# A change to a kernel

A Trainium2 kernel in raw Bass. Each change is traced through the code before it is run; then its result is given, and at the end why.

## The inputs

From the reference program:

~~~python
D_MODEL = 2048
BATCH = 1
SEQ = 256
DEPTH = 1
HEAD_DIM = 128
ATTN_WIDTH = 3 * D_MODEL // 4
N_ATTN_HEADS = ATTN_WIDTH // HEAD_DIM
ATTN_GROUPS = ((128, 1), (512, 4), (2048, 16))
N_GROUPS = len(ATTN_GROUPS)
HEADS_PER_GROUP = N_ATTN_HEADS // N_GROUPS
ATTN_OUT_WIDTH = HEADS_PER_GROUP * HEAD_DIM
BAND = 128
ROPE_THETA = 10000.0
POOL_WIDTH = D_MODEL // 4
POOL_WINDOWS = (2, 4, 8, 16)
POOL_GROUP = POOL_WIDTH // len(POOL_WINDOWS)
IN_WIDTH = 3 * ATTN_WIDTH + POOL_WIDTH + 2 * D_MODEL
PEER_HEADS = 8
PEER_QUERY_DIM = 256
PEER_HALF = PEER_QUERY_DIM // 2
PEER_N_KEYS = 128
PEER_N_EXPERTS = PEER_N_KEYS * PEER_N_KEYS
PEER_TOPK = 16
PEER_CHUNK = 128
EPS = 1e-6
CTX_LEN = 256
GRID_W = 64
DA_HEADS = 8
DA_HALF = HEAD_DIM // 2
MLA_HEADS = 8
MLA_NOPE = 128
MLA_ROPE = 64
MLA_V = 128
Q_RANK = 384
KV_RANK = 256
ROPE_DIM = 64
ROPE_BASE = 10000.0
D_FF = 5632
CONV_W = 3
N_MOD = 6
Q_BLOCK = 128
DA_WIDTH = DA_HEADS * HEAD_DIM
MLA_WIDTH = MLA_HEADS * MLA_V
def setup_inputs(seed=0):
    out = dict(first_inputs(seed))
    for name, value in second_inputs(seed + 1).items():
        if name != "x":
            out[name + "_2"] = value
    return out
def setup_inputs(seed=0):
    import zlib
    import numpy as np
    out = dict(_drawn_inputs(seed))
    spreads = {}
    factors = {'ada_b': 3.513,
     'norm1_g': 8.0,
     'pool_scale': 3.372,
     'norm2_g': 6.858,
     'final_g': 2.877,
     'norm1_w_2': 7.817,
     'q_norm_w_2': 8.0,
     'kv_norm_w_2': 8.0,
     'w_uq_2': 3.122,
     'lambda_q1_2': 4.538,
     'lambda_q2_2': 8.0,
     'lambda_k2_2': 8.0,
     'subln_w_2': 17.28,
     'norm2_w_2': 3.768,
     'conv_b_2': 8.0}
    for name, (base, spread) in spreads.items():
        noise = np.random.default_rng([zlib.crc32(name.encode()), seed]).standard_normal(out[name].shape)
        drawn = base * np.exp(spread * noise) if base else spread * noise
        out[name] = jnp.asarray(drawn.astype(out[name].dtype))
    for name, factor in factors.items():
        out[name] = (out[name] * factor).astype(out[name].dtype)
    return out
~~~

## The kernel

This version passes the check below. Parts that the changes do not touch are left out, as marked.

~~~python
from contextlib import ExitStack
import numpy as np
import concourse.bass as bass
from concourse import mybir
ALU = mybir.AluOpType
ACT = mybir.ActivationFunctionType
AX = mybir.AxisListType.X
F32 = mybir.dt.float32
F32R = mybir.dt.float32r
U32 = mybir.dt.uint32
BF16 = mybir.dt.bfloat16
P = 128
T = 256
D = 2048
KC = D // P
# ... lines 16 to 22 left out
POOLS = (2, 4, 8, 16)
# ... lines 24 to 40 left out
FF = 5632 // P
RING = 4
BANKS = 4
U = 8
PIECES = 4
# ... lines 46 to 52 stand in the diff
TILES = {}
_t = 0
for _name, _n in (("qk", 24), ("v", 12), ("gate", 36), ("branch", 8), ("wo", 16), ("wq", 16),
                  ("ahead", 16), ("first", 16), ("peer", 224), ("in2", 30), ("uq", 4), ("ukv", 2), ("wo2", 16), ("up", 88), ("down", 64)):
    TILES[_name] = _t
    _t += _n
OUTS = {}
_t = 0
for _name, _n in (("qk", 24), ("v", 12), ("gate", 40), ("branch", 32), ("wo", 16), ("wq", 16),
                  ("ahead", 16), ("first", 16), ("peer", 224), ("q2", 8), ("c2", 6), ("k2", 8), ("v2", 8), ("uq", 16), ("ukv", 16),
                  ("wo2", 16), ("up", 88), ("down", 16), ("end", 0)):
    OUTS[_name] = _t
# ... lines 65 to 92 left out
NORMS = (("a1", KC, T, D, True), ("kv", 2, TA, 2 * P, False), ("q", 3, T, 3 * P, False))
NORM_AT = {n[0]: i for i, n in enumerate(NORMS)}
RUN = {"b1": 0, "a2": 1, "ctx": 2, "b2": 3, "f2": 4}
# ... lines 96 to 105 left out
class Chain:
    def __init__(self, eng, sem):
        self.eng, self.sem, self.n, self.turn = eng, sem, 0, None
# ... lines 109 to 111 left out
    def sync(self):
        if self.turn is None:
# ... lines 114 to 123 left out
    def leave(self, turns):
        base, _, per = self.turn
        assert self.n == per, (self.n, per)
        self.n, self.turn = base + per * turns, None
def build_program(nc, A, out):
    with ExitStack() as ctx:
        def sb(name, shape, dt=F32):
            return ctx.enter_context(nc.sbuf_tensor(name, shape, dt))
        def sem(name):
            return ctx.enter_context(nc.semaphore(name))
        hT = sb("hT", [P, KC, T])
        ring = sb("ring", [P, RING, D])
        const = sb("const", [P, N_CONST])
        vec = sb("vec", [P, N_VEC])
        mod1 = sb("mod1", [P, 96])
# ... lines 139 to 146 left out
        ada = sb("ada", [P, 2, D])
        cb = sb("cb", [P, 2, D])
        arena_at = nc.lookup_mloc("arena").addr
        assert nc.lookup_mloc("ada").addr == arena_at + 105 * 1024
        assert nc.lookup_mloc("cb").addr == arena_at + 121 * 1024
        ring_low = nc.alloc_sbuf_tensor_at("ring_low", [P, RING, D], F32R, offset=nc.lookup_mloc("ring").addr)[:]
# ... lines 153 to 156 left out
        def room(kb, *shape, dt=F32):
            n = int(np.prod(shape))
            at = int(kb * 256)
            assert at + n <= 105 * 256, (kb, shape)
            v = arena[:, at:at + n]
            if dt is not F32:
                v = v.bitcast(dt)
            if len(shape) == 2:
                return v.rearrange("p (a b) -> p a b", a=shape[0])
            if len(shape) == 3:
                return v.rearrange("p (a b c) -> p a b c", a=shape[0], b=shape[1])
            return v
# ... lines 169 to 171 left out
            return vec[:, VEC[name][0]:VEC[name][1]]
        ada0 = [room(16 + 8 * j, D) for j in range(4)]
        X = room(0, KC, T)
        qk = room(16, 24, T)
# ... lines 176 to 181 stand in the diff
        cbt = cb[:, 1, :]
        rope_a = cbt[:, 0:512].rearrange("p (a b) -> p a b", a=2)
        rope_b = cbt[:, 512:1024].rearrange("p (a b) -> p a b", a=2)
        sc1 = cbt[:, 0:768].rearrange("p (a b) -> p a b", a=3)
# ... lines 186 to 195 left out
        cand = cb[:, 0, 0:EH * NCAND].rearrange("p (h i) -> p h i", h=EH)
        halves = cb[:, 1, :].bitcast(BF16).rearrange("p (a h j k) -> p a h j k", a=2, h=EH, j=TOPK)
# ... lines 198 to 203 left out
        stage = [cb[:, 1, :].rearrange("p (c t) -> p c t", t=BLK), room(72, P, BLK)]
        G0 = [room(64, NBLK // 2, 16 * BLK), cb[:, 0, :].rearrange("p (b f) -> p b f", b=NBLK // 2)]
        XF = ada[:, :, :].rearrange("p a (b c) -> p (a b) c", c=T)
        held = room(32, 16, T)
        FL, FH = split_room("first_low", 32, 16, T), split_room("first_high", 48, 16, T)
        junk_wo = room(72, D)
# ... lines 210 to 226 left out
        junk = ps[:, 4:8, :].rearrange("p a b -> p (a b)")
# ... lines 228 to 241 left out
        spare2 = cb[:, 1, 64:]
# ... lines 243 to 247 left out
        mix = cb[:, :, :].rearrange("p a (b c) -> p (a b) c", c=T)
        adaf = ada[:, :, :].rearrange("p a b -> p (a b)")
# ... lines 250 to 277 left out
                    return None, i * (per // 4) + (OUTS["down"] + n)
                return i * (11 * per // 4) + (3 + USED["down"] + 11 * n + (p - 6 if p >= 7 else p - 5)), None
            if j == PIECES - 1:
                return None, i * per + (OUTS[stage_name] + u - 1)
            return i * (3 * per) + (USED[stage_name] + 3 * u + j - 2), None
# ... lines 283 to 289 stand in the diff
        const_in = sem("const_in")
        tables_in = sem("tables_in")
        keys_in = sem("keys_in")
        c2_in = sem("c2_in")
        ctx_in = sem("ctx_in")
# ... lines 295 to 370 left out
        def _(sp):
            def load(slot, src, made, n=D):
                if made is not None:
                    sp.wait_ge(acc_full, made)
                sp.dma_start(ring[:, slot % RING, 0:n], src).then_inc(w_slot[slot % RING], 16)
            sp.dma_start(cb[:, 0, :], A["c"]).then_inc(c_in, 16)
            def rows(k):
                for j in range(2):
# ... lines 379 to 381 left out
                    sp.dma_start(ada0[r % 4], A["ada"][16 * j + k]).then_inc(a0_slot[r % 4], 16)
            rows(0)
            sp.dma_start(hT[:], A["x"]).then_inc(x_in, 16)
            sp.dma_start(cst("ones"), A["const"][:, CONST["ones"][0]:]).then_inc(const_in, 16)
            sp.dma_start(vec[:], A["vec"]).then_inc(const_in, 16)
            rows(1)
            for k in range(KC):
                load(k, A["w_in"][k], None if k < RING else k + 1 - RING)
                if k + 2 < KC:
                    rows(k + 2)
            sp.dma_start(const[:, 0:CONST["ones"][0]], A["const"][:, 0:CONST["ones"][0]]).then_inc(tables_in, 16)
            sp.dma_start(mixw, A["pool_mix"]).then_inc(tables_in, 16)
            with sp.Fori(0, (72 - WIDE_QK) // RING) as i:
                for u in range(RING):
                    load(u, A["w_in"][i * RING + (WIDE_QK + u)], i * RING + (WIDE_QK + u + 1 - RING))
            for t in range(8):
                load(t, A["w_branch"][t], 72 - RING + t + 1 if t < RING else OUTS["branch"] + 4 * (t - RING + 1))
            for name, src in (("wo", A["w_out"]), ("wq", A["peer_wq"])):
# ... lines 400 to 404 left out
            for name, src in (("ahead", A["peer_down"]), ("first", A["peer_up"])):
# ... lines 406 to 408 left out
            with sp.Fori(0, TURNS) as i:
                for u in range(32):
                    src = A["peer_down"] if u < 16 else A["peer_up"]
                    load(u, src[i * 16 + (16 + u % 16)], i * 32 + (first + u))
            first = OUTS["q2"] + 1 - RING
            with sp.Fori(0, 3) as i:
                for u in range(U):
                    load(u, A["w_in_2"][i * U + u], i * U + (first + u))
            for u in range(24, 30):
                load(u, A["w_in_2"][u], first + u)
            for t in range(4):
                load(TILES["uq"] + t, A["w_uq_2"][t], first + 30 + t, 12 * P)
            for t in range(2):
                load(TILES["ukv"] + t, A["w_ukv_2"][t], OUTS["uq"] + 4 * (t + 1))
            for t in range(16):
                load(TILES["wo2"] + t, A["w_o_2"][t],
# ... lines 425 to 427 left out
            with sp.Fori(0, 88 // RING) as i:
                for u in range(RING):
                    load(u, A["w_up_2"][i * RING + u], i * RING + (first + u))
            for u in range(RING):
                load(u, A["w_down_2"][u], first + 88 + u, 11 * P)
            with sp.Fori(0, KC - 1) as i:
                for u in range(RING):
                    if u < 3:
                        sp.wait_ge(piece_used, i * 11 + (PIECES - 1 + USED["down"] + 3 * u + 3))
                    load(u, A["w_down_2"][i * 4 + (4 + u)], None if u < 3 else i + (OUTS["down"] + 1), 11 * P)
# ... lines 438 to 440 left out
            sp.wait_ge(out_done, 64)
        @block.gpsimd
        def _(pool_e):
            def ada_load(tile, slot, src):
# ... lines 445 to 453 stand in the diff
            pool_e.dma_start(cb[:, 1, :], A["c_ctx_2"]).then_inc(c2_in, 16)
            for u in range(12):
                ada_load(64 + u, u % 2, A["ada"][96 + u])
            pool_e.wait_ge(acc_full, OUTS["wq"])
            pool_e.dma_start(keys, A["keys"]).then_inc(keys_in, 16)
            for n in range(NBLK):
                pool_e.wait_ge(g_copied, OHB + OHB * (n + 1))
                pool_e.dma_start(G0[n // 8][:, n % 8, :], stage[n % 2][:, 0:16, :].rearrange("p c t -> p (c t)"))\
                    .then_inc(g0_in[n % 2], 16)
                pool_e.dma_start(gates_dram[1:, :, n, :].rearrange("g p f -> p g f"),
                                 stage[n % 2][:, 16:, :].rearrange("p (g c) t -> p g (c t)", g=TURNS))\
                    .then_inc(g_stored[n % 2], 16)
            pool_e.wait_ge(at_ready, 16 + TWO)
            for j in range(2):
                pool_e.wait_ge(g_stored[j], 16 * NBLK // 2)
            pool_e.dma_start(cb[:, 0, :], A["c_2"]).then_inc(c2_in, 16)
            pool_e.dma_start(cb[:, 1, :], A["c_ctx_2"]).then_inc(c2_in, 16)
            pool_e.dma_start(G, gates_dram[1]).then_inc(g_in, 16)
            def turn_loads(i, last=False):
                for u in range(12):
                    ada_load(i * 12 + (76 + u), u % 2, A["ada"][i * 12 + (108 + u)])
                    if u == 7 and not last:
                        pool_e.wait_ge(at_ready, i * 16 + (32 + TWO))
                        pool_e.dma_start(G, gates_dram[i + 2]).then_inc(g_in, 16)
            with pool_e.Fori(0, TURNS - 1) as i:
                turn_loads(i)
            turn_loads(TURNS - 1, last=True)
            pool_e.wait_ge(acc_full, OUTS["peer"] + 32 * (TURNS - 1) + 16)
            pool_e.dma_start(ctxT, A["ctx"]).then_inc(ctx_in, 16)
        @block.scalar
        def _(act):
# ... lines 485 to 487 left out
            def norm(name, src, sqd, dst, shift=None, cols=T, high_to=None, also_high=None):
# ... lines 489 to 494 left out
                if shift is not None:
                    for k in range(n):
                        act.wait_ge(scaled, before(name, "scaled") + k + 1)
                        act_fn(dst[:, k, :] if high_to is None else high_to[:, k, :], dst[:, k, :], ACT.Identity,
                               bias=shift[:, k:k + 1]).then_inc(shifted, 1)
                if also_high is not None:
# ... lines 501 to 511 left out
            def shift_high(name, z, x, xh, gain, shift, blocks=range(4)):
                at = KC * RUN[name]
                for b in blocks:
                    act.wait_ge(unit_ready, at // 4 + b + 1)
# ... lines 516 to 518 left out
                    act.wait_ge(x_ready, at + 4 * b + 4)
                    act_fn(xh[:, 4 * b:4 * b + 4, :], x[:, 4 * b:4 * b + 4, :], ACT.Copy).then_inc(xh_ready, 1)
            def high(parts, stage_name, i, per, u, slot, n=PIECES * PB, pieces=PIECES, fresh=False):
                for j in range(pieces):
# ... lines 523 to 526 left out
                    elif full is None:
                        act.wait_ge(piece_used, used)
                    else:
                        act.wait_ge(acc_full, full)
                    m = (pieces * u + j) % DEEP
                    act_fn(parts[:, m, 0:w], ring[:, slot, j * PB * P:j * PB * P + w], ACT.Copy)\
# ... lines 533 to 536 left out
            act_fn(cb[:, 0, :], cb[:, 0, :], ACT.Silu).then_inc(c_silu, 1)
# ... lines 538 to 543 left out
            def x_chunk(k):
                act.wait_ge(a0_used, 2 * k + 2)
                ch.tick(act_fn(coef[:, k:k + 1], mod1[:, 16 + k:17 + k], ACT.Identity, scale=vc("norm1_g")[:, k:k + 1],
                               bias=coef_f[:, k:k + 1]))
                ch.link(act_fn(mod1[:, k:k + 1], mod1[:, k:k + 1], ACT.Identity, bias=vc("ada_b")[:, k:k + 1]))
                act.wait_ge(scaled_x, k // 4 + 1)
                ch.link(act_fn(X[:, k, :], X[:, k, :], ACT.Identity, scale=coef[:, k:k + 1], bias=mod1[:, k:k + 1]))
# ... lines 551 to 555 left out
            def bank_out(b):
                act.wait_ge(acc_full, WIDE_QK)
# ... lines 558 to 567 left out
            for u in range(WIDE_QK, 24):
                tile_in("qk", 0, 0, u + 2)
                high(W1, "qk", 0, 0, u + 2, (u + 2) % RING)
                act.wait_ge(acc_full, u + 1)
                act_fn(qk[:, u, :], ps[:, u % BANKS, 0:T], ACT.Copy).then_inc(acc_free, 1)
            def v_out(m):
                o = OUTS["v"] + 2 * m + 1
                act.wait_ge(acc_full, o + 1)
# ... lines 576 to 583 left out
            act.wait_ge(zeroed, 1)
            act.wait_ge(const_in, 32)
            for k in range(36):
                o = OUTS["gate"] + k + (4 if k > MIX_AFTER else 0)
                act.wait_ge(acc_full, o + 1)
# ... lines 589 to 594 stand in the diff
                    for g in range(4):
                        o = OUTS["gate"] + MIX_AFTER + 1 + g
                        act.wait_ge(acc_full, o + 1)
                        act_fn(pool[:, g, :], ps[:, o % BANKS, 0:T], ACT.Copy,
                               scale=vc("pool_scale")[:, g:g + 1]).then_inc(acc_free, 1)
# ... lines 600 to 617 left out
            act_fn(cb[:, 0, :], cb[:, 0, :], ACT.Silu).then_inc(c_silu, 1)
            act_fn(cb[:, 1, :], cb[:, 1, :], ACT.Silu).then_inc(c_silu, 1)
# ... lines 620 to 622 left out
            for n in range(KC + 3):
# ... lines 624 to 626 left out
                elif n < 18:
# ... lines 628 to 636 left out
            shift_high("b1", sq1, XF, XH, coef, mod1[:, 48:64])
# ... lines 638 to 642 left out
            for n in range(16):
# ... lines 644 to 647 left out
                act.wait_ge(acc_full, o + 1)
# ... lines 649 to 652 left out
            def hold(n):
                o = OUTS["ahead"] + n
                act.wait_ge(acc_full, o + 1)
# ... lines 656 to 717 left out
            for u in range(1, 17):
# ... lines 719 to 724 left out
                if u == 6:
                    act.wait_ge(c2_in, 64)
                    act_fn(cb[:, 0, :], cb[:, 0, :], ACT.Silu).then_inc(c_silu, 1)
                    act_fn(cb[:, 1, :], cb[:, 1, :], ACT.Silu).then_inc(c_silu, 1)
            def gelu(i, u):
                act.wait_ge(acc_full, i * 32 + (OUTS["peer"] + u + 1))
                act.wait_ge(at_ready, i * 16 + (16 + u + TWO - 1))
                act_fn(gl[:, u % 2, :], ps[:, u % BANKS, 0:T], ACT.Gelu).then_inc(gelu_done, 1)
            def peer_turn(i, last=False):
                for u in range(1, 33):
# ... lines 735 to 741 left out
                    if last and u in (30, 31):
                        tile_in("in2", 0, 0, u - 30)
                        act.wait_ge(a_free, TWO + 64 + 96)
# ... lines 745 to 749 left out
            with act.Fori(0, TURNS - 1) as i:
# ... lines 751 to 754 left out
            root("a2", scale=1.0 / D)
# ... lines 756 to 760 left out
            def out_copy(o, to, n=T):
                act.wait_ge(acc_full, o + 1)
                src = ps[:, o % BANKS, 0:n]
                if len(to.shape) == 3:
                    src = src.rearrange("p (a b) -> p a b", a=to.shape[1])
                return act_fn(to, src, ACT.Copy)
# ... lines 767 to 769 left out
            for n in range(31):
# ... lines 771 to 789 left out
                elif name == "k2":
                    out_copy(OUTS[name] + u, k2[:, u, :], TA).then_inc(acc_free, 1)
                elif name == "c2":
                    to = ckv[:, u, :] if u < 2 else kr if u == 2 else cq[:, u - 3, :]
                    out_copy(OUTS[name] + u, to, TA if u < 3 else T).then_inc(acc_free, 1)
                elif u % 2:
                    act.wait_ge(acc_full, OUTS[name] + u + 1)
# ... lines 797 to 805 left out
            for n in range(16):
                to = kn[:, n, :] if n < 8 else vm[:, :, (n - 8) * P:(n - 7) * P]
                out_copy(OUTS["ukv"] + n, to, TA).then_inc(acc_free, 1)
# ... lines 809 to 855 left out
            for n in range(1, KC + 3):
# ... lines 857 to 859 left out
                elif n < 18:
# ... lines 861 to 870 left out
            def gate_row(i, p):
                act.wait_ge(acc_full, i * U + (OUTS["up"] + 2 * p + 1))
                act.wait_ge(conv_ready, i * 4 + (p + TWO - 1))
                act_fn(gp[p % 2][:, 1:T + 1], ps[:, (OUTS["up"] + 2 * p) % BANKS, 0:T], ACT.Copy)\
                    .then_inc(g_row, 1)
            def gate_silu(i, p):
                act.wait_ge(conv_ready, i * 4 + (p + TWO + 1))
# ... lines 878 to 912 left out
        def _(pe):
# ... lines 914 to 938 left out
            def piece(to, parts, m, wait, slot, at, first, n, high, low, k_all):
                pe.wait_ge(lo_ready, wait)
# ... lines 941 to 948 left out
            def split_tile(name, i, per, u, to, parts, high, low, slot=None):
                for j in range(PIECES):
# ... lines 951 to 953 left out
                    ins.then_inc(piece_used if j < PIECES - 1 else acc_full, 1)
            def split_pair(name, i, per, parts, to, high, low, x_low):
                for j in range(PIECES):
                    pe.wait_ge(xl_ready, x_low + j + 1)
                    for t in range(2):
# ... lines 959 to 963 left out
                        if j == PIECES - 1:
                            ins.then_inc(acc_full, 1)
# ... lines 966 to 983 left out
            def split_values(name, i, per, m, bank_of, parts, high, low, tbs, turn=0):
                for t in range(2):
                    u = 2 * m + t
                    for j in range(PIECES):
                        pe.wait_ge(lo_ready, i * (per * PIECES) + (16 + SPLIT[name] + PIECES * u + j + 1))
                        for tb in range(tbs):
                            to, tok = bank_of(tb), slice(tb * P, (tb + 1) * P)
# ... lines 991 to 1000 left out
                        ins.then_inc(piece_used if j < PIECES - 1 else acc_full, 1)
# ... lines 1002 to 1004 left out
            for k in range(KC):
                pe.wait_ge(x1_ready, k + 1)
                for j in range(PIECES):
                    pe.wait_ge(lo_ready, 16 + SPLIT["qk"] + PIECES * k + j + 1)
                    for t in range(PB):
                        u = PB * j + t
                        to, cols = ps[:, u // 2, (u % 2) * T:(u % 2 + 1) * T], slice(t * P, (t + 1) * P)
# ... lines 1012 to 1016 left out
                    ins.then_inc(piece_used if j < PIECES - 1 else acc_full, 1)
# ... lines 1018 to 1065 left out
            for k in range(36):
                o = OUTS["gate"] + k + (4 if k > MIX_AFTER else 0)
                one(TILES["gate"] + k, o,
                    lambda s, b: blocks(ps[:, b, 0:T], s, KC, lambda c: X[:, c, :]).then_inc(acc_full, 1))
                if k == MIX_AFTER:
                    pe.wait_ge(pooled, 1)
                    for g in range(4):
                        o = OUTS["gate"] + MIX_AFTER + 1 + g
                        bank(o)
                        mm(ps[:, o % BANKS, 0:T], mixw[:, g, :], pads[2][:, g, PAD:], start=True, stop=True)\
                            .then_inc(acc_full, 1)
# ... lines 1077 to 1086 left out
            for t in range(8):
                src = attn if t % 2 == 0 else pool
                pe.wait_ge(w_slot[t % RING], 16 * ((TILES["branch"] + t) // RING + 1))
                for n in range(4):
                    o = OUTS["branch"] + 4 * t + n
                    bank(o)
                    blocks(ps[:, o % BANKS, 0:T], t, 4, lambda c: src[:, c, :], at=4 * n).then_inc(acc_full, 1)
# ... lines 1094 to 1123 left out
            def ahead(u, ks=range(KC)):
# ... lines 1125 to 1131 left out
                if ks[-1] == KC - 1:
                    ins.then_inc(acc_full, 1)
# ... lines 1134 to 1150 left out
            for u in range(16):
                bank(OUTS["first"] + u)
                for j in range(PIECES):
                    if u == 0:
                        pe.wait_ge(at_ready, PB * (j + 1) + TWO)
# ... lines 1156 to 1158 left out
                    ins.then_inc(piece_used if j < PIECES - 1 else acc_full, 1)
            def expert_tile(i, u):
                pe.wait_ge(acc_free, i * 32 + (OUTS["peer"] + u + 1))
                xh, xl = (XH, XL) if u < 16 else (ATH, ATL)
                for j in range(PIECES):
                    if u == 16:
                        pe.wait_ge(at_ready, i * 16 + (16 + PB * (j + 1) + TWO))
# ... lines 1166 to 1168 left out
                    ins.then_inc(piece_used if j < PIECES - 1 else acc_full, 1)
# ... lines 1170 to 1172 left out
            with pe.Fori(0, TURNS - 1) as i:
# ... lines 1174 to 1218 left out
            for t in range(4):
                tile = TILES["uq"] + t
                pe.wait_ge(w_slot[tile % RING], 16 * (tile // RING + 1))
                for n in range(4):
                    o = OUTS["uq"] + 4 * t + n
                    bank(o)
                    blocks(ps[:, o % BANKS, 0:T], tile, 3, lambda k: cq[:, k, :], at=3 * n).then_inc(acc_full, 1)
# ... lines 1226 to 1231 left out
            for t in range(2):
                tile = TILES["ukv"] + t
                pe.wait_ge(w_slot[tile % RING], 16 * (tile // RING + 1))
                for n in range(8):
                    o = OUTS["ukv"] + 8 * t + n
                    bank(o)
                    if t == 0:
                        ins = blocks(ps[:, o % BANKS, :], tile, 2, lambda k: ckv[:, k, :], at=2 * n)
                    else:
                        ins = tokens_first(tile % RING, o % BANKS, ckv, 2, 4, at=2 * n)
                    ins.then_inc(acc_full, 1)
# ... lines 1243 to 1298 left out
            def up_tiles(i, first):
                for u in range(first, U):
                    pe.wait_ge(acc_free, i * U + (OUTS["up"] + 2 * (u // 2) + 2))
                    for j in range(PIECES):
# ... lines 1303 to 1305 left out
                        ins.then_inc(piece_used if j < PIECES - 1 else acc_full, 1)
            up_tiles(0, 2)
            with pe.Fori(1, FF // 4) as i:
                up_tiles(i, 0)
            pe.wait_ge(hid_done, 1)
            def down_tiles(i, last=False):
                for n in range(4):
                    pe.wait_ge(acc_free, i * 4 + (OUTS["down"] + n + 1))
                    for p in range(12):
# ... lines 1315 to 1319 left out
                        ins.then_inc(piece_used if p < 11 else acc_full, 1)
# ... lines 1321 to 1325 left out
                            sum_squares("f2", c, c - 8, X, last=(c == KC - 1))
            with pe.Fori(0, 3) as i:
                down_tiles(i)
            down_tiles(3, last=True)
        @block.vector
# ... lines 1331 to 1342 stand in the diff
                dve.wait_ge(summed, i + 1)
                vv.tensor_scalar(rs[:, 0:cols], ps[:, b, 0:cols], 1.0 / width, EPS, ALU.mult, ALU.add)\
                    .then_inc(var_ready, 1)
                dve.wait_ge(std_ready, i + 1)
                ch.link(vv.reciprocal(rs[:, 0:cols], rs[:, 0:cols]))
# ... lines 1348 to 1351 left out
            def gain_of(scale, g):
                ch.link(vv.scalar_tensor_tensor(coef[:], scale, 1.0, g, ALU.add, ALU.mult))
            def mean(name):
                dve.wait_ge(sum_ready, RUN[name] + 1)
                vv.tensor_scalar(rs[:, 0:T], ps[:, 4, 0:T], 1.0 / D, EPS, ALU.mult, ALU.add).then_inc(mean_ready, 1)
# ... lines 1357 to 1380 left out
            dve.sem_inc(a_free, TWO)
            dve.sem_inc(at_ready, TWO)
            dve.sem_inc(g_copied, OHB)
            dve.sem_inc(g_full, OHB)
            def low(parts, ready, u, slot, n=PIECES * PB, pieces=PIECES):
                for j in range(pieces):
# ... lines 1387 to 1390 left out
                    vv.tensor_tensor(ring_low[:, slot, cols], ring[:, slot, cols], parts[:, m, 0:w].bitcast(F32),
# ... lines 1392 to 1399 left out
            def rows(k):
                for j in range(2):
                    r = 2 * k + j
                    dve.wait_ge(a0_slot[r % 4], 16 * (r // 4 + 1))
                    vv.tensor_tensor_reduce(ada0[r % 4], ada0[r % 4], cb[:, 0, :], 1.0, 0.0, ALU.mult, ALU.add,
                                            mod1[:, 16 * j + k:16 * j + k + 1]).then_inc(a0_used, 1)
            for k in range(ROWS_AHEAD):
                rows(k)
                if k == 0:
                    dve.wait_ge(const_in, 32)
                    vv.scalar_tensor_tensor(coef_f, vc("ada_b")[:, 16:32], 1.0, vc("norm1_g"), ALU.add, ALU.mult)\
                        .then_inc(gain_ready, 1)
            dve.wait_ge(summed, 1)
# ... lines 1413 to 1426 stand in the diff
            dve.sem_inc(xl_ready, 4)
            dve.sem_inc(xh_ready, 4)
            dve.sem_inc(scaled, KC)
            for u in range(WIDE_QK, 24):
                low(W1, SPLIT["qk"] + PIECES * u + 1, u, u % RING)
                ada_static(16 + u, mod1[:, 16 + u:17 + u])
            def rope(step, rot_n, bankn, chunk, w, a, b, cos, sin):
# ... lines 1434 to 1436 left out
                vv.tensor_tensor(chunk, a, b, ALU.add).then_inc(roped, 1)
# ... lines 1438 to 1441 left out
            at = 40
            for n in range(2):
                low(W1, SPLIT["v"] + PIECES * n + 1, n, n % RING)
            for m in range(HEADS // 2):
# ... lines 1446 to 1448 left out
                ada_static(at, mod1[:, at:at + 1])
                at += 1
# ... lines 1451 to 1453 left out
            dve.wait_ge(acc_full, OUTS["gate"])
# ... lines 1455 to 1457 left out
            def pool_rows():
                dve.wait_ge(acc_free, BANKS + OUTS["gate"] + 4)
                w = 1
                src = pads[0]
                for level in range(4):
                    to = pads[1 + level % 2]
                    ch.link(vv.tensor_tensor(to[:, level:4, PAD:], src[:, level:4, PAD:],
                                             src[:, level:4, PAD - w:PAD + T - w], ALU.add))
                    src, w = to, 2 * w
# ... lines 1467 to 1475 left out
            for u in range(8):
# ... lines 1477 to 1480 left out
                dve.wait_ge(s_ready, u + 1)
                if u:
                    dve.wait_ge(pt_ready, u)
                scores = ps[:, 4:6, :].rearrange("p a (b c) -> p (a b) c", c=T)[:, 0:3, 0:nk]
# ... lines 1485 to 1491 stand in the diff
                    pool_rows()
# ... lines 1493 to 1505 stand in the diff
                g = ga if t % 2 == 0 else gb
                for n in range(4):
                    o, c = OUTS["branch"] + 4 * t + n, 4 * (t // 2) + n
                    dve.wait_ge(acc_full, o + 1)
                    vv.tensor_tensor(g[:, c, :], g[:, c, :], ps[:, o % BANKS, 0:T], ALU.mult).then_inc(acc_free, 1)
                if t % 2:
                    c = 4 * (t // 2)
                    dve.wait_ge(acc_free, BANKS + OUTS["branch"] + 4 * (t + 1))
                    vv.tensor_tensor(ga[:, c:c + 4, :], ga[:, c:c + 4, :], gb[:, c:c + 4, :], ALU.add)\
                        .then_inc(merged, 1)
            gain_of(mod1[:, 64:80], vc("norm2_g"))
            lows(ga, GH, GL, 4)
            def row_of_next(r, junk, a_wait):
                m = r // 2 if r < 8 else r - 4
                slot = m % 2
                dve.wait_ge(a_slot[slot], a_wait + 16 * (m // 2 + 1))
                if r < 8 and r % 2 == 0:
                    ch.link(vv.tensor_tensor_reduce(junk, ada[:, slot, :], cb[:, 1, :], 1.0, 0.0, ALU.mult,
                                                    ALU.add, modt[:, 12 + m:13 + m]))
                else:
                    vv.tensor_tensor_reduce(ada[:, slot, :], ada[:, slot, :], cb[:, 0, :], 1.0, 0.0,
                                            ALU.mult, ALU.add, modt[:, m:m + 1]).then_inc(a_free, 1)
            def keep_rows(a_wait, at4, at8):
                dve.wait_ge(a_free, a_wait)
# ... lines 1530 to 1532 left out
            for n in range(17):
                for t in ((0, 1) if n == 0 else (n + 1,)):
                    low(WO if t < 16 else WP, SPLIT["wo"] + PIECES * t + 1, t, t % RING)
                if n:
                    c, o = n - 1, OUTS["wo"] + n - 1
                    dve.wait_ge(acc_full, o + 1)
                    vv.scalar_tensor_tensor(hT[:, c, :], ps[:, o % BANKS, 0:T], mod1[:, 32 + c:33 + c], hT[:, c, :],
# ... lines 1540 to 1546 stand in the diff
            split_unit("b1", hT, sq1, XF, XH, XL)
            keep_rows(TWO + 64 + 12, slice(0, 4), slice(32, 40))
            def best(to_v, to_i, rows, n):
                for r in range(n):
                    ins = vv.max(to_v[:, r, 0:8], rows[:, r, :])
# ... lines 1552 to 1574 left out
            for tb in range(2):
# ... lines 1576 to 1578 left out
                for rows, n, cols in ((slice(0, WIDE), slice(0, WIDE * TOPK), TOPK),
                                      (slice(WIDE, TOPK), slice(WIDE * TOPK, NCAND), NARROW)):
                    shape = [P, EH, rows.stop - rows.start, cols]
                    ch.tick(vv.tensor_tensor(cand[:, :, n].rearrange("p h (i j) -> p h i j", j=cols),
                                             pairs[:, :, 0, rows].unsqueeze(3).broadcast_to(shape),
                                             pairs[:, :, 1, 0:cols].unsqueeze(2).broadcast_to(shape), ALU.add))
# ... lines 1585 to 1591 left out
                ch.link(vv.tensor_scalar(cbf, caf, 4.0, 48.0, ALU.mult, ALU.add))
# ... lines 1593 to 1600 left out
                for j, pos in enumerate((caf, cbf)):
# ... lines 1602 to 1606 left out
                    for n in (8, 4, 2):
                        ch.link(vv.tensor_tensor(eq[:, :, 0:n, :], eq[:, :, 0:n, :], eq[:, :, n:2 * n, :], ALU.add))
                    ch.link(vv.tensor_tensor(ids[:, j, :].rearrange("p (h k) -> p h k", h=EH), eq[:, :, 0, :],
                                             eq[:, :, 1, :], ALU.add))
                dve.wait_ge(gate_exp, tb + 1)
                gt = ids[:, 2, :].rearrange("p (h k) -> p h k", h=EH)
                ch.link(vv.tensor_reduce(gsum, gt, AX, ALU.add))
# ... lines 1614 to 1655 left out
            for u in range(1, 17):
# ... lines 1657 to 1661 left out
                dve.wait_ge(acc_full, o + 1)
                vv.scalar_tensor_tensor(hT[:, c, :], ps[:, o % BANKS, 0:T], mod1[:, 80 + c:81 + c], hT[:, c, :],
                                        ALU.mult, ALU.add).then_inc(acc_free, 1)
            dve.wait_ge(acc_free, BANKS + OUTS["peer"])
            dve.wait_ge(c_silu, 5)
            def gated(i, u):
# ... lines 1668 to 1674 left out
                dve.wait_ge(at_ready, i * 16 + (16 + u + TWO + 1))
                dve.sem_inc(acc_free, 1)
            def expert_out(i, u):
                dve.wait_ge(acc_full, i * 32 + (OUTS["peer"] + 16 + u + 1))
                vv.scalar_tensor_tensor(hT[:, u, :], ps[:, u % BANKS, 0:T], mod1[:, 80 + u:81 + u], hT[:, u, :],
                                        ALU.mult, ALU.add).then_inc(acc_free, 1)
            def peer_turn(i, last=False):
                for u in range(1, 33):
# ... lines 1683 to 1691 left out
                        expert_out(i, u - 17)
                    if last and u > 16:
                        rows = {17: 8, 18: 9, 20: 10, 21: 11, 23: 12, 24: 13, 26: 14, 27: 15}
                        r = rows[u] if u in rows else None
# ... lines 1696 to 1702 stand in the diff
                        keep_rows_of(i)
                        ch.link(vv.tensor_tensor(mod2[:], mod2[:], vc("b_ada_2"), ALU.add))
                        ch.link(vv.tensor_tensor(modc[:], modc[:], vc("b_ada_2")[:, 0:32], ALU.add))
                        gain_of(mod2[:, 16:32], vc("norm1_w_2"))
# ... lines 1707 to 1709 left out
            def keep_rows_of(i):
                keep_rows(i * 12 + (TWO + 76 + 12), bass.ds(i * 4 + 4, 4), bass.ds(i * 8 + 40, 8))
            with dve.Fori(0, TURNS - 1) as i:
# ... lines 1713 to 1717 left out
            ch.link(vv.tensor_scalar(rs[:, T:2 * T], ps[:, 4, 0:T], 1.0 / D, EPS, ALU.mult, ALU.add))
            vv.scalar_tensor_tensor(rs[:, 0:T], rs[:, T:2 * T], EPS * D, ps[:, 5, 0:T], ALU.mult, ALU.add)\
# ... lines 1720 to 1757 left out
            for j in range(2):
                ch.tick(vv.tensor_tensor_reduce(vc(f"lambda_q{j + 1}_2"), vc(f"lambda_q{j + 1}_2"),
                                                vc(f"lambda_k{j + 1}_2"), 1.0, 0.0, ALU.mult, ALU.add,
# ... lines 1761 to 1767 left out
            ch.link(vv.tensor_scalar(small[:, 14:15], small[:, 14:15], -LAMBDA_INIT, None, ALU.add))
# ... lines 1769 to 1778 left out
            def prob2(u):
# ... lines 1780 to 1784 left out
                if two == 2:
# ... lines 1786 to 1788 left out
                    vv.scalar_tensor_tensor(w[:, 0, :], w[:, 0, :], small[:, s0:s0 + 1], w[:, 1, :],
                                            ALU.mult, ALU.add).then_inc(p_ready, 1)
# ... lines 1791 to 1804 left out
            for s in range(32):
# ... lines 1806 to 1808 left out
                if s in (20, 22):
                    b = (s - 20) // 2
                    dve.wait_ge(sub_sum, b + 1)
                    ch.link(vv.tensor_scalar(rs8[:, 4 * b:4 * b + 2, :].rearrange("p a b -> p (a b)"), ps[:, 1, :],
                                             1.0 / P, EPS, ALU.mult, ALU.add))
                    vv.tensor_scalar(rs8[:, 4 * b + 2:4 * b + 4, :].rearrange("p a b -> p (a b)"), ps[:, 3, :],
                                     1.0 / P, EPS, ALU.mult, ALU.add).then_inc(sub_var, 1)
# ... lines 1816 to 1833 left out
            for n in range(1, 17):
                low(WO2 if n < 15 else WF, SPLIT["wo2"] + PIECES * (n + 1) + 1, n + 1, (n + 1) % RING)
                c, o = n - 1, OUTS["wo2"] + n - 1
                dve.wait_ge(acc_full, o + 1)
                vv.scalar_tensor_tensor(hT[:, c, :], ps[:, o % BANKS, 0:T], mod2[:, 32 + c:33 + c], hT[:, c, :],
                                        ALU.mult, ALU.add).then_inc(acc_free, 1)
# ... lines 1840 to 1842 left out
            dve.sem_inc(conv_ready, TWO)
# ... lines 1844 to 1848 left out
            def conv(i, p):
# ... lines 1850 to 1852 left out
                ch.link(vv.tensor_scalar(c, g[:, 1:T + 1], cw[:, 1, f], vc("conv_b_2")[:, f], ALU.mult, ALU.add))
                ch.link(vv.scalar_tensor_tensor(c, g[:, 0:T], cw[:, 0, f], c, ALU.mult, ALU.add))
                vv.scalar_tensor_tensor(c, g[:, 2:T + 2], cw[:, 2, f], c, ALU.mult, ALU.add)\
                    .then_inc(conv_ready, 1)
            def hidden(i, p):
# ... lines 1858 to 1860 left out
                dve.wait_ge(acc_full, i * U + (o + 1))
# ... lines 1862 to 1873 left out
            with dve.Fori(0, FF // 4 - 1) as i:
# ... lines 1875 to 1879 left out
            def down_out(i, n):
                dve.wait_ge(acc_full, i * 4 + (OUTS["down"] + n + 1))
                c = i * 4 + n
                vv.scalar_tensor_tensor(hT[:, c, :], ps[:, (OUTS["down"] + n) % BANKS, 0:T],
                                        mod2[:, bass.ds(i * 4 + 80 + n, 1)] if not isinstance(i, int) else
                                        mod2[:, 4 * i + 80 + n:4 * i + 81 + n], hT[:, c, :],
                                        ALU.mult, ALU.add).then_inc(acc_free, 1)
# ... lines 1887 to 1894 left out
            with dve.Fori(0, 3) as i:
# ... lines 1896 to 1914 left out
def constants():
# ... lines 1916 to 1944 left out
    count = np.stack([1.0 / np.minimum(t + 1, w) for w in POOLS])
    put("rcount", np.broadcast_to(count, (P, 4, T)).copy())
    return c
def kernel(**inputs):
# ... lines 1949 to 1959 left out
    rows1 = a["ada_w"][0].T.reshape(96, P, D)
    rows2 = a["w_ada_2"][0].T.reshape(96, P, D)
# ... lines 1962 to 2002 left out
    A = {k: nc.dram_tensor(f"in_{k}", v.shape, F32, kind="ExternalInput").ap() for k, v in arrays.items()}
# ... lines 2004 to 2007 left out
~~~

## The check

Each version is built for the chip and then run in the instruction-level simulator with its race detector on. The run must end, and the outputs must be finite and agree with the reference within bounds. A version can fail by a data race, a semaphore race, a deadlock, NaN or inf, wrong values, a read of memory that it has not written, or a refusal by the build. The simulator fills memory that was never written with NaN and refuses most reads of bytes that still belong to an earlier tile. The race detector takes semaphore waits and drains, with what follows from them, as order. Queue order serves between TensorE's matmuls and transposes, except in the row-tile case below; on another engine it does not order a compute instruction's write after an earlier compute instruction's read, whatever the distance. It also counts as data races, when nothing orders them, two engines on one PSUM bank and 32-partition quadrant, reads included; two matmuls from different row tiles of one tiling mode into one bank and quadrant; and two Pool instructions in which different Q7 cores both read or both write the same 16 partitions, the cores being counted from each operand's start partition. A wait on an engine's compute instruction covers its earlier compute instructions. Most reads of SBUF or PSUM bytes last written under another tensor's name are refused, padding included.

## Change 1, to the kernel above

~~~diff
--- before.py
+++ after.py
@@ -46,7 +46,17 @@
 APART = 64 / 1024
 DEEP = 2 * PIECES
 WIDE_QK = 16
-ROWS_AHEAD = 3
+ROWS_AHEAD = 2
+GATE_ROWS = (7, 7, 5, 7, 6, 6, 5, 5)
+ROW_SLOT = [r % 2 for r in range(16)] + [j % 4 for j in range(26)] + [(3, 0, 1)[j % 3] for j in range(12)] + \
+    [j % 2 for j in range(10)]
+ROW_TURN = [ROW_SLOT[:r].count(ROW_SLOT[r]) for r in range(64)]
+TWO_SLOTS = ROW_SLOT.count(0)
+def row_free(r):
+    before_it = [q for q in range(r) if ROW_SLOT[q] == ROW_SLOT[r]]
+    return TWO + before_it[-1] + 1 if before_it else None
+def rows_of_slot(s):
+    return max(r for r in range(64) if ROW_SLOT[r] == s) + 1
 PB = 4
 OHT, OHB = 4, 4
 TWO = 2
@@ -176,6 +186,7 @@
         v1 = room(40, 2, HEADS * P)
         ga = room(52, KC, T)
         gb = room(68, KC, T)
+        row_room = [ada[:, 0, :], ada[:, 1, :], room(68, D), room(76, D)]
         pads = [room(84 + 4.25 * j, 4, PAD + T) for j in range(3)]
         attn = room(96.75, SLOTS, T)
         pool = room(100.75, 4, T)
@@ -283,7 +294,7 @@
         w_slot = [sem(f"w_slot{j}") for j in range(RING)]
         acc_full = sem("acc_full")
         acc_free = sem("acc_free")
-        a_slot = [sem(f"a_slot{j}") for j in range(2)]
+        a_slot = [sem(f"a_slot{j}") for j in range(4)]
         a_free = sem("a_free")
         x_in = sem("x_in")
         c_in = sem("c_in")
@@ -445,9 +456,12 @@
                 pool_e.wait_ge(a_free, tile + 1)
                 pool_e.dma_start(ada[:, slot, :], src).then_inc(a_slot[slot], 16)
             pool_e.wait_ge(a0_used, 32)
-            with pool_e.Fori(0, 32) as i:
-                for u in range(2):
-                    ada_load(i * 2 + u, u, A["ada"][i * 2 + (32 + u)])
+            for r in range(64):
+                if row_free(r) is not None:
+                    pool_e.wait_ge(a_free, row_free(r))
+                elif ROW_SLOT[r] >= 2:
+                    pool_e.wait_ge(acc_full, OUTS["gate"])
+                pool_e.dma_start(row_room[ROW_SLOT[r]], A["ada"][32 + r]).then_inc(a_slot[ROW_SLOT[r]], 16)
             pool_e.wait_ge(a_free, TWO + 64)
             pool_e.wait_ge(acc_full, OUTS["branch"])
             pool_e.dma_start(cb[:, 0, :], A["c_2"]).then_inc(c2_in, 16)
@@ -589,6 +603,10 @@
                 if k < 4:
                     act_fn(pads[0][:, k, PAD:], ps[:, o % BANKS, 0:T], ACT.Copy).then_inc(acc_free, 1)
                 else:
+                    if k == 20:
+                        act.wait_ge(a_free, TWO + rows_of_slot(2))
+                    if k == 28:
+                        act.wait_ge(a_free, TWO + rows_of_slot(3))
                     to = ga[:, k - 4, :] if k < 20 else gb[:, k - 20, :]
                     act_fn(to, ps[:, o % BANKS, 0:T], ACT.Sigmoid).then_inc(acc_free, 1)
                 if k == MIX_AFTER:
@@ -1331,12 +1349,11 @@
         def _(dve):
             ch = Chain(dve, dve_done)
             vv = nc.vector
-            def ada_row(slot, wait, c_row, to):
-                dve.wait_ge(a_slot[slot], wait)
-                vv.tensor_tensor_reduce(ada[:, slot, :], ada[:, slot, :], c_row, 1.0, 0.0, ALU.mult, ALU.add,
-                                        to).then_inc(a_free, 1)
             def ada_static(tile, to):
-                ada_row(tile % 2, 16 * ((tile - 32) // 2 + 1), cb[:, 0, :], to)
+                r = tile - 32
+                at = row_room[ROW_SLOT[r]]
+                dve.wait_ge(a_slot[ROW_SLOT[r]], 16 * (ROW_TURN[r] + 1))
+                vv.tensor_tensor_reduce(at, at, cb[:, 0, :], 1.0, 0.0, ALU.mult, ALU.add, to).then_inc(a_free, 1)
             def norm(name, src, dst, gain, shift_cols=None, cols=T, b=4):
                 i = NORM_AT[name]
                 _, n, _, width, _ = NORMS[i]
@@ -1413,14 +1430,17 @@
             vv.tensor_scalar(rs[:, 0:T], ps[:, 4, 0:T], 1.0 / D, EPS, ALU.mult, ALU.add).then_inc(var_ready, 1)
             dve.wait_ge(std_ready, 1)
             ch.link(vv.reciprocal(rs[:, 0:T], rs[:, 0:T]))
-            for b in range(4):
+            def scale_x(b):
                 vv.tensor_tensor(X[:, 4 * b:4 * b + 4, :], hT[:, 4 * b:4 * b + 4, :],
                                  rs[:, 0:T].unsqueeze(1).broadcast_to([P, 4, T]), ALU.mult).then_inc(scaled_x, 1)
+            scale_x(0)
             for k in range(KC):
                 dve.wait_ge(x1_high, k + 1)
                 vv.tensor_tensor(XL1[:, k, :], X[:, k, :], XH1[:, k, :].bitcast(F32), ALU.subtract)\
                     .then_inc(x1_ready, 1)
                 low(W1, SPLIT["qk"] + PIECES * k + 1, k, k % RING)
+                if k % 4 == 2 and k < 14:
+                    scale_x(k // 4 + 1)
                 if k + ROWS_AHEAD < KC:
                     rows(k + ROWS_AHEAD)
             dve.wait_ge(x1_ready, KC)
@@ -1485,7 +1505,7 @@
                 ch.link(vv.scalar_tensor_tensor(s, scores, SM1, mask, ALU.mult, ALU.add))
                 ch.link(vv.tensor_reduce(small[:, 2:3], s, mybir.AxisListType.XY, ALU.max))
                 vv.tensor_scalar(small[:, 0:1], small[:, 2:3], -1.0, None, ALU.mult).then_inc(max_ready, 1)
-                if at < 96:
+                for _ in range(2):
                     ada_static(at, mod1[:, at:at + 1])
                     at += 1
                 if u == 2:
@@ -1493,13 +1513,9 @@
                 dve.wait_ge(exp_ready, u + 1)
                 ch.link(vv.reciprocal(small[:, 3:4], small[:, 1:2]))
                 vv.tensor_scalar(s, s, small[:, 3:4], None, ALU.mult).then_inc(p_ready, 1)
-                for _ in range(3):
-                    if at < 96:
-                        ada_static(at, mod1[:, at:at + 1])
-                        at += 1
-            while at < 96:
-                ada_static(at, mod1[:, at:at + 1])
-                at += 1
+                for _ in range(GATE_ROWS[u] - 2):
+                    ada_static(at, mod1[:, at:at + 1])
+                    at += 1
             dve.wait_ge(a_free, 2 + 64)
             ch.link(vv.tensor_tensor(mod1[:, 32:96], mod1[:, 32:96], vc("ada_b")[:, 32:96], ALU.add))
             for t in range(8):
@@ -1540,7 +1556,7 @@
                                             ALU.mult, ALU.add).then_inc(acc_free, 1)
                     if n == 1:
                         dve.wait_ge(c_silu, 3)
-                    row_of_next(n - 1, junk_wo, 32 * 16)
+                    row_of_next(n - 1, junk_wo, 16 * TWO_SLOTS)
             dve.wait_ge(acc_free, BANKS + OUTS["wq"])
             mean("b1")
             invert("b1")
@@ -1696,7 +1712,7 @@
                     else:
                         r = u // 2 if u % 2 else None
                     if r is not None:
-                        row_of_next(r, junk, i * 96 + 16 * 38)
+                        row_of_next(r, junk, i * 96 + 16 * (TWO_SLOTS + 6))
                     if u == 32 and not last:
                         keep_rows_of(i)
                     if u == 28 and last:
~~~

### Trace

1. The hunks, in diff order.
- Constants: `ROWS_AHEAD` 3→2; `GATE_ROWS`, `ROW_SLOT`, `ROW_TURN`, `TWO_SLOTS`, `row_free` and `rows_of_slot` are new.
- `row_room`: two `ada` halves plus `room(68, D)` and `room(76, D)`.
- `a_slot`: 2→4 semaphores.
- Pool: the 64 row loads are unrolled, gated by `a_free` or `acc_full`.
- ACT: `a_free` waits at k=20 and k=28 before the `gb` writes.
- DVE: `ada_row` removed, `ada_static` rewritten.
- DVE: `scale_x` is spread over the k loop.
- DVE attention: 2 rows before exp, `GATE_ROWS[u] - 2` after.
- `row_of_next` bases: 32*16 → 16*TWO_SLOTS, and 16*38 → 16*(TWO_SLOTS+6).

2. Table arithmetic. `ROW_SLOT` has 16+26+12+10 = 64 entries. Slot 0: 8+7+4+5 = 24. Slot 1: 8+7+4+5 = 24. Slot 2: 6. Slot 3: 6+4 = 10. The sum is 64, so `TWO_SLOTS` = 24 is right for slots 0 and 1 alike. The last slot 2 row is r = 16+22 = 38, so `rows_of_slot(2)` = 39. The last slot 3 row is r = 42+9 = 51, giving 52. `row_free` names `TWO`, defined further down the module but read only at call time.

3. Row count. Tiles 32..39 come from `ada_static(16 + u, ...)` for u = 16..23. Then `at = 40`, and the v loop adds one per m. `GATE_ROWS` sums to 7+7+5+7+6+6+5+5 = 48, so `at` must be 48 when attention starts. Does it reach 48? `v1 = room(40, 2, HEADS * P)` spans 12 KiB up to `ga` at 52, so HEADS = 12 and the loop gives 46. The three lines after the increment are left out and have room for two more rows. The table's breaks agree with 48: rows 16..41 are 26 = 7+7+5+7 (u=0..3), 42..53 are 12 = 6+6, and 54..63 are 10 = 5+5. If only 46 were reached, `dve.wait_ge(a_free, 2 + 64)` would hang; the printed lines do not show that, so some risk stays.

4. Load pairing. Rows 0 and 1 have no predecessor and slot < 2, so only `a0_used` 32 gates them; formerly `a_free` ≥ 1 and ≥ 2 were met by the initial `sem_inc(a_free, TWO)`. Row 2 waits for `a_free` ≥ 2+0+1 = 3, the completion of row 0. Row 16 (slot 0) follows row 14: 17. Row 18 (slot 2) and row 19 (slot 3) wait for `acc_full` ≥ OUTS["gate"]. Row 22 follows 18: 21. Row 42 (slot 3) follows row 39: 42. Row 54 (slot 0) follows row 52: 55. Row 63 (slot 1) follows row 61: 64. Each increment sits on the in-place reduction that reads and writes the slot, so read and write are both finished before the next DMA.

5. Semaphore sharing. Could two DMAs be in flight on one `a_slot`? Row r's load waits for the DVE to finish the previous row of that slot, and that row had itself waited for `16 * (ROW_TURN + 1)`. One is in flight at most, as the Trainium skill's DMA engine page asks of a semaphore per in-flight slot.

6. Can Pool and DVE wait on each other? Pool stops at row 18 until the v tiles are done; DVE up to row 15 needs only slots 0 and 1, already issued. DVE itself waits for `acc_full` ≥ OUTS["gate"] before attention. Each later load depends only on a smaller row number, and both sides go in order. No cycle.

7. Slot memory. `room(68, D)` is 68..76 KiB, exactly `gb[:, 0:8]`; `room(76, D)` is 76..84 KiB, `gb[:, 8:16]`. `ga` ends at 68 and `pads` start at 84. Earlier tenants such as the split parts are left out; PE reads of them for qk and v end by `acc_full` = OUTS["gate"], and the ACT and DVE splitting that fed those matmuls precedes them. Attention scratch cannot sit in `gb`, since ACT fills `gb` while attention runs. Both new slots are arena views, as `gb` is, and the DMA writes all 8 KiB before the DVE read.

8. ACT side. k=20 writes `gb` chunk 0 after `a_free` ≥ 41, so row 38 is complete. k=28 writes chunk 8 after `a_free` ≥ 54, so row 51 is complete. No DMA into these slots remains, because each was consumed. The overlap closes on these two waits.

9. Do those waits deadlock? Row 38 runs in u=3 (rows 35..41; 35 and 36 before the exp wait), so it needs `exp_ready` 4. Row 51 is in u=5 (48..53) and needs `exp_ready` 6. ACT must issue exp 3 before k=20 and exp 5 before k=28. The interleave is left out. With one unit every four tiles and the last at k ≤ 35, unit u falls at k ≤ 4u+7, thus 19 and 27: both in time. PE may run four banks ahead of ACT (up to tile 23), so scores 3 are reachable. `pool_rows` in u=2 needs only the first four gate outputs.

10. `scale_x`. Block 0 goes before the loop; k=2 issues 1, k=6 issues 2, k=10 issues 3; `k < 14` stops a fifth. ACT's `x_chunk(k)` needs `scaled_x` ≥ k//4+1; chunk 4 needs 2, issued after k=2, while DVE at k=3 waits only for chunk 3. The blocks touch `X` chunks ACT has not begun, since `x_chunk` waits for them. `rs[:, 0:T]` has no printed writer inside the loop.

11. `ROWS_AHEAD` = 2. Rows 0 and 1 come first, then `rows(k + 2)` for k = 0..13: 32 increments of `a0_used`, as Pool expects. `x_chunk(k)` needs 2k+2, and rows k are done before iteration k; even chunk k+1 before tile k's split would be met. Only an ACT running two chunks ahead would hang; the driver loop is unseen. It fits in the few left-out lines as chunk, `tile_in`, `high`. SP issues rows k+2 after `load(k)`, which needs `acc_full` ≥ k-3: met by tile k-4.

12. Later waits. `ada_load(64, 0)` follows the `a_free` ≥ 66 wait, so everything is consumed. The wo phase adds 12 rows, 6 per slot: base 24*16 in wo, 30*16 in the peer turns; the old 32 and 38 shift by the same 8. `keep_rows` thresholds count `a_free`, still 64 rows. `mod1[:, 32:96]` is read after `a_free` ≥ 66. Two added semaphores are small against the 256 on the core, of which some are reserved, unless the kernel is near the limit. No printed line uses `ada_row` any more. The reduction's SBUF operands all start at partition 0, legal and not the cross-quadrant case of the skill's VectorE page.

13. Weighing. The riskiest new access is the DMA and DVE use of `gb`'s bytes as row slots; it is closed by the `acc_full` gate before and by the `a_free` 41 and 54 waits after. What remains is a hang from the unseen interleave or an `at` other than 48; the exact agreement of the table breaks with `GATE_ROWS` speaks against it. The forecast is that the version passes.

Verdict before the run: it passes the check (chance of passing: 80 in 100).

### Result

The version deadlocked.

~~~text
DeadlockException: Deadlock detected!
simulate(): machine quiescent with 47 timeline(s) still parked — deadlock:
  core 0 I-1873: parked on SemWait { wait: SyncWait { sync_type: semaphore, id: 116, ant_name: Some("c2_in"), wait_mode: sem_ge_imm, wait_value: Some(32), wait_reg: None }, receive_overhead_ns: 8 }
  core 0 I-22106: parked on SemWait { wait: SyncWait { sync_type: semaphore, id: 110, ant_name: Some("a_free"), wait_mode: sem_ge_imm, wait_value: Some(66), wait_reg: None }, receive_overhead_ns: 7 }
  core 0 I-227: parked on SemWait { wait: SyncWait { sync_type: semaphore, id: 104, ant_name: Some("acc_full"), wait_mode: sem_ge_imm, wait_value: Some(84), wait_reg: None }, receive_overhead_ns: 0 }
  core 0 I-8308: parked on SemWait { wait: SyncWait { sync_type: semaphore, id: 105, ant_name: Some("acc_free"), wait_mode: sem_ge_imm, wait_value: Some(81), wait_reg: None }, receive_overhead_ns: 29 }
[cut]
~~~

## Trying a fix

Step 3 found it: `a_free` 66 cannot be reached with 62 rows reduced, so `c2_in` 32, `acc_free` 81 and `acc_full` 84 stay parked behind it. The message is cut. The repair must supply the missing rows before that wait; restoring the removed closing loop does so.

~~~diff
--- before.py
+++ after.py
@@ -1517,4 +1517,7 @@
                     ada_static(at, mod1[:, at:at + 1])
                     at += 1
+            while at < 96:
+                ada_static(at, mod1[:, at:at + 1])
+                at += 1
             dve.wait_ge(a_free, 2 + 64)
             ch.link(vv.tensor_tensor(mod1[:, 32:96], mod1[:, 32:96], vc("ada_b")[:, 32:96], ALU.add))
~~~

The loop reduces whatever tiles remain below 96, likely 94 and 95, whose loads use slots 0 and 1 and wait only for earlier rows. That brings `a_free` to 66. The order of rows 38 and 51 is unchanged, and the run had already passed attention. The remaining risk is a later fault, such as a slot count or a race in the row slots, that the deadlock hid. Chance of passing: 85 in 100.

The patched version passed the check.

The run confirms that the deadlock is gone and that waits, races and values hold in the simulator; the patched version was not run on a chip. The patch cures the fault by supplying the missing rows. It gives up a part of the change: the fixed table no longer places every row, and the two left over run after the last attention unit. Setting the first entry of `GATE_ROWS` to 9 is an alternative that no run tested. That exactly two rows remain rests partly on left-out lines, as "likely" in the forecast says.

## Why change 1 failed

The code's own semaphore count decides: a wait on `a_free` is met only by increments that come before it, and here the DVE is both the waiter and the only engine that supplies them. Before the change, `while at < 96` absorbed any shortfall, whatever the start value of `at` and the rows per unit. The code settles that a chip would hang too, though no chip run shows it.

The trace in hindsight. Step 3 went wrong. It derived `HEADS = 12`, found that "the loop gives 46", and then set the count aside with "three lines after the increment are left out and have room for two more rows" and "The table's breaks agree with 48". The breaks were written by the same change as `GATE_ROWS`, so their agreement was no independent evidence. The removed `while at < 96`, with its `if at < 96` guards, showed that the old kernel never needed an exact sum: 46 plus 8 × 4 gives 78, and the loop supplied 18 more. No step listed the removed loop.

Step 9's row ranges are off by two: u=3 handles rows 33 to 39 and u=5 rows 46 to 51. Rows 38 and 51 still fall in those units, so its conclusion stands, and in the patched version as well. Step 12's "still 64 rows" is false for the failing version, where the DVE runs 62. Step 13 repeats the circular agreement, although the hang through `at` that it names as a remaining risk was the real fault.

To carry over. When a guarded catch-up loop such as `while at < 96` is replaced by a fixed table, add the rows from every call site and compare the total with the final semaphore wait. Do not accept another table from the same change as confirmation of the start value.
